# A change to a kernel

A Trainium2 kernel in raw Bass. Each change is traced through the code before it is run; then its result is given, and at the end why.

## The inputs

From the reference program:

~~~python
D_MODEL = 1024
BATCH = 1
SEQ = 512
DEPTH = 2
CHUNK = 64
N_MIXERS = 3
DEEPNORM_ALPHA = (2 * DEPTH) ** 0.25
DEEPNORM_BETA = (8 * DEPTH) ** -0.25
LN_EPS = 1e-5
RMS_EPS = 1e-6
NEG_INF = -1e30
GLA_HEADS = 4
GLA_DK = D_MODEL // 2 // GLA_HEADS
GLA_DV = D_MODEL // GLA_HEADS
GLA_GATE_RANK = 16
GLA_TAU = 16.0
GLA_HK = GLA_HEADS * GLA_DK
GLA_HV = GLA_HEADS * GLA_DV
RPA_HEADS = 16
RPA_HEAD_DIM = D_MODEL // RPA_HEADS
RPA_LEFT_CHUNKS = 8
RPA_BAND = (RPA_LEFT_CHUNKS + 1) * CHUNK
RPA_MAX_REL = 128
MLA_HEADS = 8
MLA_NOPE = 128
MLA_ROPE = 64
MLA_V = 128
MLA_Q_RANK = 384
MLA_KV_RANK = 256
MLA_QK = MLA_NOPE + MLA_ROPE
ROPE_BASE = 10000.0
Q_BLOCK = 128
FFN_HIDDEN = -(-8 * D_MODEL // (3 * 256)) * 256
N_GLA = len(range(0, DEPTH, N_MIXERS))
N_RPA = len(range(1, DEPTH, N_MIXERS))
N_MLA = len(range(2, DEPTH, N_MIXERS))
kernel_name = "hybrid_gla_chunkrel_mla_deepnorm"
_drawn_inputs = setup_inputs
def setup_inputs(seed: int = 0) -> dict:
    key = jax.random.key(seed)
    ks = jax.random.split(key, 20)
    D = D_MODEL
    gla_cols = 2 * GLA_HK + 2 * GLA_HV + GLA_GATE_RANK
    mla_cols = MLA_Q_RANK + MLA_KV_RANK + MLA_ROPE
    return {
        "x": jax.random.normal(ks[0], (BATCH, SEQ, D), jnp.float32),
        "gla_w_in": _w(ks[1], (N_GLA, D, gla_cols), D),
        "gla_w_gate_up": _w(ks[2], (N_GLA, GLA_GATE_RANK, GLA_HK), GLA_GATE_RANK),
        "gla_b_gate": 0.1 * jax.random.normal(ks[3], (N_GLA, GLA_HK), jnp.float32),
        "gla_norm_g": 1.0 + 0.02 * jax.random.normal(ks[4], (N_GLA, GLA_HV), jnp.float32),
        "gla_w_out": _w(ks[5], (N_GLA, GLA_HV, D), GLA_HV, DEEPNORM_BETA),
        "rpa_w_in": _w(ks[6], (N_RPA, D, 3 * D), D),
        "rpa_rel_bias": 0.5 * jax.random.normal(ks[7], (N_RPA, RPA_HEADS, 2 * RPA_MAX_REL + 1), jnp.float32),
        "rpa_w_out": _w(ks[8], (N_RPA, D, D), D, DEEPNORM_BETA),
        "mla_w_in": _w(ks[9], (N_MLA, D, mla_cols), D),
        "mla_q_norm_g": 1.0 + 0.02 * jax.random.normal(ks[10], (N_MLA, MLA_Q_RANK), jnp.float32),
        "mla_kv_norm_g": 1.0 + 0.02 * jax.random.normal(ks[11], (N_MLA, MLA_KV_RANK), jnp.float32),
        "mla_w_uq": _w(ks[12], (N_MLA, MLA_Q_RANK, MLA_HEADS * MLA_QK), MLA_Q_RANK),
        "mla_w_ukv": _w(ks[13], (N_MLA, MLA_KV_RANK, MLA_HEADS * (MLA_NOPE + MLA_V)), MLA_KV_RANK),
        "mla_w_out": _w(ks[14], (N_MLA, MLA_HEADS * MLA_V, D), MLA_HEADS * MLA_V, DEEPNORM_BETA),
        "ffn_w_in": _w(ks[15], (DEPTH, D, 2 * FFN_HIDDEN), D),
        "ffn_w_out": _w(ks[16], (DEPTH, FFN_HIDDEN, D), FFN_HIDDEN, DEEPNORM_BETA),
        "ln_g": 1.0 + 0.02 * jax.random.normal(ks[17], (DEPTH, 2, D), jnp.float32),
        "ln_b": 0.02 * jax.random.normal(ks[18], (DEPTH, 2, D), jnp.float32),
    }
def setup_inputs(seed=0):
    import zlib
    import numpy as np
    out = dict(_drawn_inputs(seed))
    spreads = {}
    factors = {'gla_b_gate': 6.384, 'gla_norm_g': 8.0, 'rpa_rel_bias': 2.886}
    for name, (base, spread) in spreads.items():
        noise = np.random.default_rng([zlib.crc32(name.encode()), seed]).standard_normal(out[name].shape)
        drawn = base * np.exp(spread * noise) if base else spread * noise
        out[name] = __import__('jax').numpy.asarray(drawn.astype(out[name].dtype))
    for name, factor in factors.items():
        out[name] = (out[name] * factor).astype(out[name].dtype)
    return out
~~~

## The kernel

This version passes the check below. Parts that the changes do not touch are left out, as marked.

~~~python
from contextlib import ExitStack
import numpy as np
import concourse.bass as bass
from concourse import mybir
F32 = mybir.dt.float32
F32R = mybir.dt.float32r
I32 = mybir.dt.int32
ALU = mybir.AluOpType
ACT = mybir.ActivationFunctionType
AX = mybir.AxisListType
P = 128
D_MODEL = 1024
SEQ = 512
DEPTH = 2
CHUNK = 64
ALPHA = (2 * DEPTH) ** 0.25
LN_EPS = 1e-5
NEG_INF = -1e30
KD = D_MODEL // P
TILES = SEQ // P
HALF = 512
CHUNKS = SEQ // CHUNK
GLA_HEADS = 4
GLA_DK = D_MODEL // 2 // GLA_HEADS
GLA_DV = D_MODEL // GLA_HEADS
# ... lines 26 to 30 left out
RPA_D = D_MODEL // RPA_HEADS
# ... lines 32 to 34 left out
FFN = -(-8 * D_MODEL // (3 * 256)) * 256
# ... lines 36 to 51 left out
TAIL = 4
def build_program(nc, a):
    ctx = ExitStack()
    with ctx:
        place = [(nc.sbuf_base + 31) // 32 * 32]
        def sb_at(name, shape, dt, offset):
            return nc.alloc_sbuf_tensor_at("s_" + name, shape, dt, offset=offset)
        def sb(name, shape, dt=F32):
            size = 4
            for s in shape[1:]:
                size *= s
            at = place[0]
            place[0] += (size + 31) // 32 * 32
            return sb_at(name, shape, dt, at)
        def sem(name):
            return ctx.enter_context(nc.semaphore(name))
        raw = sb("raw", [P, RAWS, 2, SLAB])
        w_hi = sb("w_hi", [P, RING, SLAB], F32R)
        w_lo = sb("w_lo", [P, RING, SLAB], F32R)
        t_hi = sb("t_hi", [P, KD, SEQ], F32R)
        t_lo = sb("t_lo", [P, KD, SEQ], F32R)
        h = sb("h", [P, TILES, D_MODEL])
        gb_at = place[0]
        ln_gb = sb("ln_gb", [P, 2, D_MODEL])
        region = place[0]
        a_hi = sb("a_hi", [P, KF, SEQ], F32R)
        a_lo = sb("a_lo", [P, KF, SEQ], F32R)
        region_end = place[0]
        gate_at = place[0]
        gate_s = sb("gate_s", [P, 2, SEQ])
        prod_at = place[0]
        prod = sb("prod", [P, 2, SEQ])
        prod_end = place[0]
# ... lines 85 to 90 stand in the diff
        rstd = sb("rstd", [P, TILES])
        bn_o = sb("bn_o", [P, TILES, GLA_HEADS, 6])
        mv_o = sb("mv_o", [P, TILES, GLA_HEADS, 2])
        var_eps_o = sb("var_eps_o", [P, TILES, GLA_HEADS])
        rstd_o = sb("rstd_o", [P, TILES, GLA_HEADS])
        shift_o = sb("shift_o", [P, TILES, GLA_HEADS])
        decay = sb("decay", [P, GLA_HEADS * CHUNKS])
        b_gate = sb("b_gate", [P, GLA_HEADS])
        far_bias = sb("far_bias", [P, RPA_HEADS])
        UNITS = RPA_HEADS * TILES
        neg_max = sb("neg_max", [P, UNITS])
        row_sum = sb("row_sum", [P, UNITS])
        inv_sum = sb("inv_sum", [P, UNITS])
        def carve(start, end):
            at = [start]
            def get(name, shape, dt=F32):
                size = 4
                for s in shape[1:]:
                    size *= s
                t = sb_at(name, shape, dt, at[0])
                at[0] += size
                assert at[0] <= end, name
                return t
            return get, at
        get, at = carve(region, region_end)
        g_v = get("g_v", [P, TILES, D_MODEL])
        g_q = get("g_q", [P, GLA_HEADS, SEQ])
        g_ki = get("g_ki", [P, GLA_HEADS, SEQ])
        g_ke = get("g_ke", [P, GLA_HEADS, SEQ])
        rg_at = at[0]
        g_rg = get("g_rg", [P, TILES, D_MODEL])
        on_at = at[0]
        g_on = get("g_on", [P, TILES, D_MODEL])
        kt_at = at[0]
        g_kt = get("g_kt", [P, 2, GLA_HK])
        g_state = get("g_state", [P, 2, GLA_HEADS, GLA_DV])
        g_am = get("g_am", [P, 2, GLA_HEADS * P])
        get, _ = carve(rg_at, region_end)
        wg_hi = get("wg_hi", [P, KD, P], F32R)
        wg_lo = get("wg_lo", [P, KD, P], F32R)
        wg_raw = get("wg_raw", [P, KD, GLA_RANK])
        get, _ = carve(on_at, region_end)
        x_t = get("x_t", [P, KD, SEQ])
        get, _ = carve(on_at, region_end)
        g_e = get("g_e", [P, GLA_HEADS, SEQ])
        g_c = get("g_c", [P, GLA_HEADS, SEQ])
        get, _ = carve(kt_at, region_end)
        g_low = get("g_low", [GLA_RANK, SEQ])
# ... lines 139 to 144 stand in the diff
        r_k_hi = get("r_k_hi", [P, 2, 2, SEQ], F32R)
        r_k_lo = get("r_k_lo", [P, 2, 2, SEQ], F32R)
        r_b = get("r_b", [P, 2, 2, 2 * P])
        pt_hi = get("pt_hi", [P, TILES * (TILES + 1), P], F32R)
        pt_lo = get("pt_lo", [P, TILES * (TILES + 1), P], F32R)
        r_o = get("r_o", [P, RPA_PAIRS - 1, SEQ])
        r_half = get("r_half", [P, SEQ])
        get, _ = carve(gb_at, region)
        r_p = get("r_p", [P, 4, SEQ])
        assert place[0] <= nc.sbuf_usable_end, (place[0], nc.sbuf_usable_end)
        bank = [ctx.enter_context(nc.psum_tensor(f"bank{i}", [P, HALF], F32)) for i in range(8)]
        raw_full = [sem(f"raw_full{i}") for i in range(RAWS)]
        first_full = [sem(f"first_full{i}") for i in range(4)]
        first_hi = sem("first_hi")
        first_lo = sem("first_lo")
        hi_done = sem("hi_done")
        lo_done = sem("lo_done")
        slab_done = sem("slab_done")
        consts = sem("consts")
        x_full = [sem(f"x_full{i}") for i in range(3)]
        x_hi = sem("x_hi")
        x_lo = sem("x_lo")
        h_full = sem("h_full")
        small_full = sem("small_full")
        gb_full = sem("gb_full")
        dve_step = sem("dve_step")
        pool_step = sem("pool_step")
        act_step = sem("act_step")
# ... lines 173 to 178 stand in the diff
        turned_hi = [sem(f"turned_hi{n}") for n in range(4)]
        turned_lo = [sem(f"turned_lo{n}") for n in range(4)]
        silu_done = [sem(f"silu_done{n}") for n in range(2)]
        prod_done = [sem(f"prod_done{n}") for n in range(2)]
        a_hi_done = [sem(f"a_hi_done{n}") for n in range(2)]
        a_lo_done = [sem(f"a_lo_done{n}") for n in range(2)]
        tok_done = [sem(f"tok_done{n}") for n in range(3)]
        tok_out = [sem(f"tok_out{n}") for n in range(3)]
        wg_ready = sem("wg_ready")
        low_done = sem("low_done")
        low_out = sem("low_out")
        up_done = sem("up_done")
        abs_done = sem("abs_done")
        min_done = sem("min_done")
        log_done = sem("log_done")
        cum_done = sem("cum_done")
        rest_done = sem("rest_done")
        exps_done = sem("exps_done")
        rg_done = sem("rg_done")
        qk_scaled = sem("qk_scaled")
        zeroed = sem("zeroed")
        ke_turned = sem("ke_turned")
        ke_out = sem("ke_out")
        sc_done = sem("sc_done")
        sc_masked = sem("sc_masked")
        upd_done = sem("upd_done")
        state_done = sem("state_done")
        intra_done = sem("intra_done")
        inter_done = sem("inter_done")
# ... lines 208 to 241 left out
        LN_BANKS = [[(6, 7), (2, 3), (4, 5), (0, 1)], [(4, 5), (0, 1), (2, 3), (6, 7)],
# ... lines 243 to 259 left out
        def _(sp):
            def load_pair(pair, slot):
                sp.dma_start(raw[:, slot, :, :], a["stream"][pair]).then_inc(raw_full[slot], 16)
            for j in range(2):
                cols = slice(j * HALF, (j + 1) * HALF)
                sp.dma_start(raw[:, 0, 0, cols], a["stream"][0][:, 0, cols]).then_inc(first_full[2 * j], 16)
# ... lines 266 to 276 left out
            with sp.Fori(1, SLABS // (2 * RAWS)) as i:
                for slot in range(RAWS):
                    sp.wait_ge(hi_done, i * (2 * RAWS) + (2 * slot + 2 - 2 * RAWS))
                    sp.wait_ge(lo_done, i * (2 * RAWS) + (2 * slot + 2 - 2 * RAWS))
                    load_pair(i * RAWS + slot, slot)
            for t in range(TILES - 1):
                sp.wait_ge(normed[3], t + 1)
                sp.dma_start(a["out"][t * P:(t + 1) * P, :], h[:, t, :]).then_inc(out_full, 16)
            for half in range(2):
                sp.wait_ge(normed[3], TILES + half)
                cols = slice(half * HALF, (half + 1) * HALF)
                sp.dma_start(a["out"][(TILES - 1) * P:, cols], h[:, TILES - 1, cols]).then_inc(out_full, 16)
            sp.wait_ge(out_full, 16 * (TILES + 1))
        @block.scalar
        def _(act):
            def split_hi(n, i=None):
# ... lines 293 to 297 left out
                if n >= RING:
                    act.wait_ge(slab_done, more * RING + (n - RING + 1))
                nc.scalar.activation(w_hi[:, n % RING, :], raw[:, pair % RAWS, n % 2, :],
                                     ACT.Copy).then_inc(hi_done, 2 if n == 1 else 1)
            def turned_high(which, t, banks):
                for half in range(2):
                    act.wait_ge(turned[which], 2 * t + half + 1)
                    nc.scalar.activation(
                        t_hi[:, 4 * half:4 * half + 4, t * P:(t + 1) * P],
                        bank[banks[t][half]][:, :].rearrange("p (k c) -> p k c", k=4),
                        ACT.Copy).then_inc(turned_hi[which], 1)
            def load_gb(n):
                if n > 0:
                    act.wait_ge(normed[n - 1], TILES)
                act.dma_start(ln_gb[:, :, :], a["ln_gb"][n].partition_broadcast(P)).then_inc(gb_full, 16)
            def token_major(which, n0, bank_of, copy_out):
                for half in range(2):
                    for k in range(KD // 2):
                        n = n0 + half * (KD // 2) + k
                        split_hi(n + RING)
                    for t in range(TILES):
                        if t < TILES - 1:
                            act.wait_ge(tok_done[which], half * (TILES - 1) + t + 1)
                        else:
                            act.wait_ge(slab_done, n0 + (half + 1) * (KD // 2))
                        copy_out(half, t, bank[bank_of(half, t)]).then_inc(tok_out[which], 1)
            def out_projection(n0, slabs, ln):
                banks = LN_BANKS[ln]
                for k in range(slabs - TAIL):
# ... lines 327 to 332 stand in the diff
                split_hi(behind + 1)
                turned_high(ln, 1, banks)
                split_hi(behind + 2)
                split_hi(behind + 3)
                turned_high(ln, 2, banks)
                turned_high(ln, 3, banks)
            def feed_forward(f, n0):
                def body(i, first):
                    for c in range(2):
                        act.wait_ge(slab_done, i * RING + (n0 + 2 * c + 1))
                        if not first:
                            act.wait_ge(prod_done[f], i * 2 + (c - 1))
                        nc.scalar.activation(gate_s[:, c, :], bank[GATE_BANKS[f][c]][:, :], ACT.Silu).then_inc(silu_done[f], 1)
                        split_hi(n0 + 2 * c + RING, i)
                        split_hi(n0 + 2 * c + 1 + RING, i)
                        act.wait_ge(prod_done[f], i * 2 + (c + 1))
                        nc.scalar.activation(a_hi[:, bass.ds(i * 2 + c, 1), :], prod[:, bass.ds(c, 1), :],
                                             ACT.Copy).then_inc(a_hi_done[f], 1)
                body(0, True)
                with act.Fori(1, KF // 2) as i:
                    body(i, False)
            for j in range(2):
                cols = slice(j * HALF, (j + 1) * HALF)
                act.wait_ge(first_full[2 * j], 16)
                nc.scalar.activation(w_hi[:, 0, cols], raw[:, 0, 0, cols], ACT.Copy).then_inc(first_hi, 1)
                act.wait_ge(first_full[2 * j + 1], 16)
                nc.scalar.activation(t_hi[:, j, :], x_t[:, j, :], ACT.Copy).then_inc(first_hi, 1)
            act.wait_ge(first_hi, 4)
            for i in range(3):
# ... lines 362 to 373 left out
            for hd in range(GLA_HEADS):
                act.wait_ge(up_done, hd + 1)
                nc.scalar.activation(g_e[:, hd, :], bank[hd][:, :], ACT.Abs, bias=b_gate[:, hd:hd + 1]).then_inc(abs_done, 1)
# ... lines 377 to 379 left out
            nc.scalar.activation(g_e[:, :, :], g_e[:, :, :], ACT.Ln, bias=1.0).then_inc(log_done, 1)
# ... lines 381 to 389 left out
            for half in range(2):
# ... lines 391 to 394 left out
                for t in range(TILES):
                    if t < TILES - 1:
                        act.wait_ge(tok_done[1], half * (TILES - 1) + t + 1)
                    else:
                        act.wait_ge(slab_done, GLA_R + (half + 1) * (KD // 2))
# ... lines 400 to 408 left out
            def normalise_o(t):
                act.wait_ge(shift_done, t + 1)
                for hd in range(GLA_HEADS):
# ... lines 412 to 415 left out
                    last = nc.scalar.activation(g_on[:, t, hd * GLA_DV:(hd + 1) * GLA_DV], o, ACT.Identity,
                                                bias=shift_o[:, t, hd:hd + 1], scale=rstd_o[:, t, hd:hd + 1])
# ... lines 418 to 447 left out
            def k_high(p, hd):
                act.wait_ge(slab_done, RPA_KQ + 2 * p + 1)
# ... lines 450 to 457 left out
            def q_high(p, hd):
                act.wait_ge(slab_done, RPA_KQ + 2 * p + 2)
                rows = own_half(hd)
                nc.scalar.activation(r_q[rows, p % 2, hd, :], bank[1][rows, :], ACT.Copy, scale=RPA_D ** -0.5).then_inc(q_hi_done, 1)
            def head_half(hd):
# ... lines 463 to 465 left out
                own, other = own_half(hd % 2), other_half(hd % 2)
                nc.scalar.activation(r_half[own, :], bank[6 + hd % 2][other, :], ACT.Copy).then_inc(o_half, 1)
# ... lines 468 to 489 left out
            def pair_high(p):
                if p == 0:
                    act.wait_ge(slab_done, RPA_OUT)
# ... lines 493 to 499 left out
            act.wait_ge(normed[1], TILES)
            for s in range(UNITS + 2):
                p, step, t = s // (2 * TILES), s % (2 * TILES), s % TILES
                if s < UNITS:
# ... lines 504 to 506 left out
                    nc.scalar.activation(r_p[:, s % 4, 0:(t + 1) * P], bank[2 + s % 2][:, 0:(t + 1) * P], ACT.Exp,
                                         bias=neg_max[:, s:s + 1], accum_out=row_sum[:, s:s + 1]).then_inc(exp_done, 1)
# ... lines 509 to 526 left out
                    load_bias(p + 1)
                if 0 <= s - PAIR_HIGH < RPA_PAIRS - 2:
                    pair_high(s - PAIR_HIGH)
                if s == UNITS - 2:
                    pair_high(RPA_PAIRS - 2)
            act.wait_ge(p_turned, UNITS)
            load_gb(2)
            head_half(RPA_HEADS - 2)
            last_pair_high(0)
            head_half(RPA_HEADS - 1)
            last_pair_high(1)
            out_projection(RPA_OUT, KD, 2)
            load_gb(3)
            feed_forward(1, FFN_IN[1])
            out_projection(FFN_OUT[1], KF, 3)
        @block.gpsimd
        def _(pool):
            steps = [0]
            def own(ins):
                steps[0] += 1
                ins.then_inc(pool_step, 1)
                pool.wait_ge(pool_step, steps[0])
            def split_lo(n, i=None):
                if n >= SLABS:
                    return
                more = 0 if i is None else i
                pair = n // 2
                pool.wait_ge(hi_done, more * RING + (n + 1))
                nc.gpsimd.tensor_tensor(w_lo[:, n % RING, :], raw[:, pair % RAWS, n % 2, :],
# ... lines 556 to 563 stand in the diff
                    split_lo(n0 + k + RING)
                behind = n0 + slabs - TAIL + RING
                ln_rstd(ln, 0)
                ln_rstd(ln, 1)
                split_lo(behind)
                ln_rstd(ln, 2)
                split_lo(behind + 1)
                split_lo(behind + 2)
                ln_rstd(ln, 3)
                split_lo(behind + 3)
            def feed_forward(n0):
                with pool.Fori(0, KF // 2) as i:
                    for c in range(RING):
                        split_lo(n0 + c + RING, i)
            nc.gpsimd.memset(ident[:, :], 0.0).then_inc(consts, 1)
            nc.gpsimd.memset(causal[:, :, :], 1.0).then_inc(consts, 1)
            nc.gpsimd.memset(minus_half[:, :], -0.5).then_inc(consts, 1)
            nc.gpsimd.memset(keep[:, :], 1.0).then_inc(consts, 1)
            pool.wait_ge(consts, 4)
            nc.gpsimd.affine_select(out=ident[:, :], in_=ident[:, :], compare_op=ALU.not_equal, fill=1.0, base=0,
                                    pattern=[[-1, P]], channel_multiplier=1).then_inc(consts, 1)
            nc.gpsimd.affine_select(out=causal[:, :, :], in_=causal[:, :, :], compare_op=ALU.is_ge, fill=0.0, base=0,
                                    pattern=[[0, GLA_HEADS], [1, P]], channel_multiplier=-1).then_inc(consts, 1)
            pool.wait_ge(consts, 6)
            nc.gpsimd.memset(causal[0:CHUNK, :, CHUNK:P], 0.0).then_inc(consts, 1)
            nc.gpsimd.memset(keep[:, :].rearrange("p (c i) -> p c i", i=CHUNK)[:, :, 0:1], 0.0).then_inc(consts, 1)
            pool.wait_ge(first_lo, 4)
            for n in range(1, RING):
                split_lo(n)
            for n in range(GLA_V, GLA_R):
                split_lo(n + RING)
            for half in range(2):
                for k in range(KD // 2):
                    split_lo(GLA_R + half * (KD // 2) + k + RING)
                for t in range(TILES):
                    cols = slice(half * HALF, (half + 1) * HALF)
                    pool.wait_ge(tok_out[1], half * TILES + t + 1)
                    nc.gpsimd.tensor_tensor(g_rg[:, t, cols], g_rg[:, t, cols], norm_g[:, cols], ALU.mult).then_inc(rg_done, 1)
            for n in range(GLA_QK, GLA_OUT):
                split_lo(n + RING)
            for t in range(TILES):
                pool.wait_ge(o_stats, t + 1)
                own(nc.gpsimd.tensor_scalar(var_eps_o[:, t, :], mv_o[:, t, :, 1], LN_EPS, None, ALU.add))
# ... lines 607 to 612 left out
            def bias_relative(p):
                pool.wait_ge(bias_full[p % 2], 32 * (p // 2 + 1))
                for hd in range(2):
                    own(nc.gpsimd.tensor_scalar(r_b[:, p % 2, hd, :], r_b[:, p % 2, hd, :],
# ... lines 617 to 622 left out
            bias_relative(1)
            for p in range(1, RPA_PAIRS - 1):
                split_lo(RPA_KQ + 2 * p + RING)
                split_lo(RPA_KQ + 2 * p + 1 + RING)
                bias_relative(p + 1)
            split_lo(RPA_OUT + RING - 2)
            for p in range(RPA_PAIRS - 1):
                pool.wait_ge(o_hi, p + 1)
                nc.gpsimd.tensor_tensor(t_lo[:, p, :], r_o[:, p, :], t_hi[:, p, :].bitcast(F32), ALU.subtract).then_inc(o_lo, 1)
                if p == 0:
                    split_lo(RPA_OUT + RING - 1)
            out_projection(RPA_OUT, KD, 2)
            feed_forward(FFN_IN[1])
            out_projection(FFN_OUT[1], KF, 3)
        @block.vector
        def _(dve):
            steps = [0]
            def own(ins):
                steps[0] += 1
                ins.then_inc(dve_step, 1)
                dve.wait_ge(dve_step, steps[0])
            def turned_low(which, t, banks):
                for half in range(2):
                    dve.wait_ge(turned_hi[which], 2 * t + half + 1)
                    nc.vector.tensor_tensor(
                        t_lo[:, 4 * half:4 * half + 4, t * P:(t + 1) * P],
                        bank[banks[t][half]][:, :].rearrange("p (k c) -> p k c", k=4),
                        t_hi[:, 4 * half:4 * half + 4, t * P:(t + 1) * P].bitcast(F32),
                        ALU.subtract).then_inc(turned_lo[which], 1)
# ... lines 652 to 680 stand in the diff
                residual(1)
                normalise(1)
                if ln < 3:
                    turned_low(ln, 0, banks)
                residual(2)
                if ln < 3:
                    turned_low(ln, 1, banks)
                normalise(2)
                residual(3)
                normalise(3)
                if ln < 3:
                    turned_low(ln, 2, banks)
                    turned_low(ln, 3, banks)
            def feed_forward(f, n0):
                def body(i):
                    for c in range(2):
                        dve.wait_ge(slab_done, i * RING + (n0 + 2 * c + 2))
                        dve.wait_ge(silu_done[f], i * 2 + (c + 1))
                        nc.vector.tensor_tensor(prod[:, c, :], gate_s[:, c, :], bank[UP_BANKS[f][c]][:, :], ALU.mult).then_inc(prod_done[f], 1)
                        dve.wait_ge(a_hi_done[f], i * 2 + (c + 1))
                        nc.vector.tensor_tensor(a_lo[:, bass.ds(i * 2 + c, 1), :], prod[:, bass.ds(c, 1), :],
                                                a_hi[:, bass.ds(i * 2 + c, 1), :].bitcast(F32), ALU.subtract).then_inc(a_lo_done[f], 1)
                body(0)
                with dve.Fori(1, KF // 2) as i:
                    body(i)
            for j in range(2):
                cols = slice(j * HALF, (j + 1) * HALF)
                dve.wait_ge(first_hi, 2 * j + 1)
                nc.vector.tensor_tensor(w_lo[:, 0, cols], raw[:, 0, 0, cols], w_hi[:, 0, cols].bitcast(F32),
# ... lines 710 to 725 left out
            for hd in range(GLA_HEADS):
# ... lines 727 to 730 left out
                nc.vector.tensor_scalar(g_c[:, hd, :], bank[hd][:, :], b_gate[:, hd:hd + 1], 0.0, ALU.add, ALU.min).then_inc(min_done, 1)
            dve.wait_ge(min_done, GLA_HEADS)
            dve.wait_ge(log_done, 1)
            own(nc.vector.tensor_tensor(g_c[:, :, :], g_c[:, :, :], g_e[:, :, :], ALU.subtract))
            dve.wait_ge(consts, 8)
            for hd in range(GLA_HEADS):
                nc.vector.tensor_tensor_scan(g_c[:, hd, :], keep[:, :], g_c[:, hd, :], 0.0, ALU.mult, ALU.add).then_inc(cum_done, 1)
# ... lines 738 to 743 left out
            for hd in range(GLA_HEADS):
                b_q, b_k = bank[4 + 2 * (hd % 2)], bank[5 + 2 * (hd % 2)]
                dve.wait_ge(slab_done, GLA_QK + 2 * hd + 1)
                nc.vector.scalar_tensor_tensor(out=g_q[:, hd, :], in0=b_q[:, :], scalar=GLA_DK ** -0.5, in1=g_q[:, hd, :],
                                               op0=ALU.mult, op1=ALU.mult).then_inc(qk_scaled, 1)
                dve.wait_ge(slab_done, GLA_QK + 2 * hd + 2)
                nc.vector.tensor_tensor(g_ke[:, hd, :], b_k[:, :], g_ke[:, hd, :], ALU.mult).then_inc(qk_scaled, 1)
                nc.vector.tensor_tensor(g_ki[:, hd, :], b_k[:, :], g_ki[:, hd, :], ALU.mult).then_inc(qk_scaled, 1)
# ... lines 752 to 757 left out
            def update_state(c):
# ... lines 759 to 765 left out
                banks = (6, 7) if c % 2 == 0 else (2, 3)
                for hd in range(GLA_HEADS):
                    new = g_state[:, (c + 1) % 2, hd, :]
                    upd = bank[banks[hd // 2]][:, (hd % 2) * GLA_DV:(hd % 2 + 1) * GLA_DV]
                    if c == 0:
                        last = nc.vector.tensor_copy(new, upd)
                    else:
                        last = nc.vector.scalar_tensor_tensor(
                            out=new, in0=g_state[:, c % 2, hd, :], scalar=decay[:, hd * CHUNKS + c:hd * CHUNKS + c + 1],
                            in1=upd, op0=ALU.mult, op1=ALU.add)
# ... lines 776 to 778 left out
            def gate_o(t):
# ... lines 780 to 782 left out
                nc.vector.tensor_tensor(g_on[:, t, :], g_on[:, t, :], g_rg[:, t, :], ALU.mult).then_inc(y_done, 1)
            mask_scores(0)
            for t in range(TILES):
# ... lines 786 to 803 left out
                own(last)
# ... lines 805 to 810 left out
                nc.vector.scalar_tensor_tensor(out=shift_o[:, t, :], in0=mv_o[:, t, :, 0], scalar=-1.0,
                                               in1=rstd_o[:, t, :], op0=ALU.mult, op1=ALU.mult).then_inc(shift_done, 1)
# ... lines 813 to 823 left out
            def q_low(p, hd):
                rows = own_half(hd)
                dve.wait_ge(q_hi_done, 2 * p + hd + 1)
                nc.vector.scalar_tensor_tensor(out=r_q[other_half(hd), p % 2, hd, :], in0=bank[1][rows, :],
                                               scalar=RPA_D ** -0.5, in1=r_q[rows, p % 2, hd, :].bitcast(F32),
                                               op0=ALU.mult, op1=ALU.subtract).then_inc(q_lo_done, 1)
            def add_bias(s):
# ... lines 831 to 837 left out
                nc.vector.tensor_tensor(blk, blk, r_b[:, p % 2, hd, 2 * P - near:2 * P], ALU.add).then_inc(s_biased, 1)
# ... lines 839 to 845 left out
            def scale_weights(s):
                dve.wait_ge(inverted, s + 1)
                w = r_p[:, s % 4, 0:(s % TILES + 1) * P]
                nc.vector.tensor_scalar(w, w, inv_sum[:, s:s + 1], None, ALU.mult).then_inc(p_scaled, 1)
# ... lines 850 to 855 left out
            def head_sum(hd):
# ... lines 857 to 860 left out
                nc.vector.tensor_tensor(r_o[rows, p % (RPA_PAIRS - 1), :], bank[6 + hd % 2][rows, :], r_half[rows, :],
                                        ALU.add).then_inc(o_summed, 1)
# ... lines 863 to 905 left out
        def _(pe):
            def three(out, l_hi, l_lo, r_hi, r_lo, start, stop, skip=False):
                nc.tensor.matmul(out, l_hi, r_hi, start=start, stop=False, skip_group_check=skip)
                nc.tensor.matmul(out, l_hi, r_lo, start=False, stop=False, skip_group_check=skip)
                return nc.tensor.matmul(out, l_lo, r_hi, start=False, stop=stop, skip_group_check=skip)
            def columns_piece(n, b, ks, toks=slice(0, SEQ)):
                s = n % RING
                for k in ks:
                    cols = slice(k * P, (k + 1) * P)
                    last = three(bank[b][:, toks], w_hi[:, s, cols], w_lo[:, s, cols], t_hi[:, k, toks], t_lo[:, k, toks],
                                 k == 0, k == KD - 1)
                return last
            def token_major(which, n0, bank_of, free=None, behind_ln=None):
                def part(half, kk, t, js=range(2)):
                    n = n0 + half * (KD // 2) + kk
                    for j in js:
                        k = 2 * kk + j
                        toks = slice(t * P, (t + 1) * P)
                        cols = slice(j * HALF, (j + 1) * HALF)
                        last = three(bank[bank_of(half, t)][:, :], t_hi[:, k, toks], t_lo[:, k, toks],
                                     w_hi[:, n % RING, cols], w_lo[:, n % RING, cols], k == 0, k == KD - 1)
                    if kk == KD // 2 - 1 and t < TILES - 1:
                        last.then_inc(tok_done[which], 1)
                    return last
                for half in range(2):
                    groups = [(0, 1), (2, 3)] if half == 0 and behind_ln is not None else [(0, 1, 2, 3)]
                    for g, tiles in enumerate(groups):
                        for kk in range(KD // 2):
                            n = n0 + half * (KD // 2) + kk
                            if which == 0 and n == n0:
                                for j in range(2):
                                    pe.wait_ge(first_lo, 2 * j + 2)
                                    for t in tiles:
                                        last = part(half, kk, t, (j,))
                                last.then_inc(slab_done, 1)
                                continue
                            if g == 0:
                                pe.wait_ge(lo_done, n + 1)
                            if which == 0 and half == 0:
                                pe.wait_ge(x_lo, kk)
                            for t in tiles:
# ... lines 947 to 950 left out
                                last = part(half, kk, t)
                            if g == len(groups) - 1:
                                last.then_inc(slab_done, 1)
                            elif kk in (1, 2):
                                turn_normed(behind_ln, kk + 1)
            def turn(which, t, src, banks):
                for half in range(2):
                    for k in range(4):
                        last = nc.tensor.transpose(bank[banks[t][half]][:, k * P:(k + 1) * P],
                                                   src[:, t, (4 * half + k) * P:(4 * half + k + 1) * P], ident[:, :])
                    last.then_inc(turned[which], 1)
            def turn_normed(ln, t):
                pe.wait_ge(normed[ln], t + 1)
                turn(ln, t, h, LN_BANKS[ln])
            def out_part(n0, slabs, l_hi, l_lo, ln, k, t, halves=range(2)):
                toks = slice(t * P, (t + 1) * P)
                s = (n0 + k) % RING
                for half in halves:
                    cols = slice(half * HALF, (half + 1) * HALF)
                    last = three(bank[LN_BANKS[ln][t][half]][:, :], l_hi[:, k, toks], l_lo[:, k, toks],
                                 w_hi[:, s, cols], w_lo[:, s, cols], k == 0, k == slabs - 1)
                return last
            def out_projection(n0, slabs, l_hi, l_lo, ln, ready, free, first=None, beside=None, early=False):
                def part(k, t):
                    return out_part(n0, slabs, l_hi, l_lo, ln, k, t)
                groups = [(0, 1), (2, 3)] if first else [(0, 1, 2, 3)]
                for g, tiles in enumerate(groups):
                    for k in range(slabs - TAIL):
                        if g == 0:
                            pe.wait_ge(lo_done, n0 + k + 1)
                            ready(k)
                        for t in tiles:
                            if early and t == 0:
                                continue
                            if k == 0:
                                free(t)
                            last = part(k, t)
                        if g == len(groups) - 1:
# ... lines 989 to 1012 stand in the diff
                for g in range(2):
                    pe.wait_ge(turned_lo[ln], 4 * g + 4)
                    for c in range(RING):
                        if g == 0:
                            pe.wait_ge(lo_done, n0 + c + 1)
                        last = columns_piece(n0 + c, bank_of(c), range(KD), slice(g * 2 * P, (g + 1) * 2 * P))
                        if g == 1:
                            last.then_inc(slab_done, 1)
                        elif c in (1, 2):
                            turn_normed(ln, c + 1)
                with pe.Fori(1, KF // 2) as i:
                    for c in range(RING):
                        pe.wait_ge(lo_done, i * RING + (n0 + c + 1))
                        pe.wait_ge((prod_done if c % 2 else silu_done)[f], i * 2 + (c // 2 - 1))
                        columns_piece(n0 + c, bank_of(c), range(KD)).then_inc(slab_done, 1)
            token_major(0, GLA_V, lambda half, t: 4 * half + t)
            pe.wait_ge(wg_ready, 2)
            pe.wait_ge(tok_out[0], 1)
            for k in range(KD):
                last = three(bank[0][:, :], wg_hi[:, k, :], wg_lo[:, k, :], t_hi[:, k, :], t_lo[:, k, :], k == 0, k == KD - 1)
            last.then_inc(low_done, 1)
            pe.wait_ge(low_out, 1)
            pe.wait_ge(small_full, 64)
            pe.wait_ge(tok_out[0], TILES)
            for hd in range(GLA_HEADS):
                nc.tensor.matmul(bank[hd][:, :], w_up[:, hd * GLA_DK:(hd + 1) * GLA_DK], g_low[:, :],
                                 start=True, stop=True).then_inc(up_done, 1)
            def r_free(half, t):
# ... lines 1041 to 1046 left out
            for hd in range(GLA_HEADS):
                for is_k in range(2):
                    n = GLA_QK + 2 * hd + is_k
                    pe.wait_ge(lo_done, n + 1)
# ... lines 1051 to 1054 left out
                    columns_piece(n, 4 + 2 * (hd % 2) + is_k, range(KD)).then_inc(slab_done, 1)
# ... lines 1056 to 1067 left out
            def updates(c):
                t, rows = c // 2, slice((c % 2) * CHUNK, (c % 2 + 1) * CHUNK)
                banks = (6, 7) if c % 2 == 0 else (2, 3)
                for hd in range(GLA_HEADS):
                    last = nc.tensor.matmul(bank[banks[hd // 2]][:, (hd % 2) * GLA_DV:(hd % 2 + 1) * GLA_DV],
# ... lines 1073 to 1135 left out
            out_projection(GLA_OUT, KD, t_hi, t_lo, 0, lambda k: None, gla_out_free, TAIL, gla_beside)
# ... lines 1137 to 1151 left out
            def kq_piece(n, is_q, k, p):
                if k == 0:
                    pe.wait_ge(lo_done, n + 1)
# ... lines 1155 to 1159 left out
                if k == KD - 1:
                    last.then_inc(slab_done, 1)
# ... lines 1162 to 1206 left out
            for s in range(UNITS + 1):
# ... lines 1208 to 1221 left out
                if first >= 0:
                    k = first // 2
                    pe.wait_ge(lo_done, RPA_OUT + k + 1)
# ... lines 1225 to 1228 left out
                    out_part(RPA_OUT, KD, t_hi, t_lo, 2, k, 0, (first % 2,))
# ... lines 1230 to 1243 left out
            out_projection(RPA_OUT, KD, t_hi, t_lo, 2, rpa_out_ready, rpa_out_free, TAIL, rpa_beside, early=True)
# ... lines 1245 to 1255 left out
def kernel(x, gla_w_in, gla_w_gate_up, gla_b_gate, gla_norm_g, gla_w_out,
# ... lines 1257 to 1269 left out
    stream = np.concatenate(
# ... lines 1271 to 1273 left out
        + [_token_major(r_in[:, 2 * D_MODEL:]),
           _paired(_columns(r_in[:, D_MODEL:2 * D_MODEL]), _columns(r_in[:, :D_MODEL])), _rows(np.asarray(rpa_w_out)[0])]
# ... lines 1276 to 1278 left out
    last = rel[:, 2 * RPA_MAX_REL:]
    arrays = {
# ... lines 1281 to 1289 left out
        "ln_gb": np.ascontiguousarray(np.stack([np.asarray(ln_g), np.asarray(ln_b)], axis=2).reshape(2 * DEPTH, 2, D_MODEL)),
# ... lines 1291 to 1294 left out
    aps["out"] = nc.dram_tensor("out", (SEQ, D_MODEL), F32, kind="ExternalOutput").ap()
    build_program(nc, aps)
    r = run_bass_kernel_spmd(nc, [arrays], core_ids=[0])
    return r.results[0]["out"].reshape(1, SEQ, D_MODEL)
~~~

## The check

Each version is built for the chip and then run in the instruction-level simulator with its race detector on. The run must end, and the outputs must be finite and agree with the reference within bounds. A version can fail by a data race, a semaphore race, a deadlock, NaN or inf, wrong values, a read of memory that it has not written, or a refusal by the build. The simulator fills memory that was never written with NaN and refuses most reads of bytes that still belong to an earlier tile.

## Change 1, to the kernel above

~~~diff
--- before.py
+++ after.py
@@ -85,6 +85,9 @@
         ident = sb("ident", [P, P])
         causal = sb("causal", [P, GLA_HEADS, P])
         minus_half = sb("minus_half", [P, GLA_HEADS])
+        half_sum = sb("half_sum", [P, TILES, 2])
+        neg_mean = sb("neg_mean", [P, TILES])
+        sq_sum = sb("sq_sum", [P, TILES])
         bn = sb("bn", [P, TILES, 12])
         mv = sb("mv", [P, TILES, 2])
         var_eps = sb("var_eps", [P, TILES])
@@ -139,6 +142,8 @@
         w_up = get("w_up", [GLA_RANK, GLA_HK])
         norm_g = sb_at("norm_g", [P, D_MODEL], F32, gate_at)
         keep = sb_at("keep", [P, SEQ], F32, prod_at)
+        squared = sb_at("squared", [P, D_MODEL], F32, gate_at)
+        centred = sb_at("centred", [P, D_MODEL], F32, prod_at)
         get, _ = carve(region, prod_end)
         r_v = get("r_v", [P, TILES, RPA_HEADS, 2, RPA_D], F32R)
         r_q = get("r_q", [P, 2, 2, SEQ], F32R)
@@ -173,6 +178,8 @@
         out_full = sem("out_full")
         acc_done = [sem(f"acc_done{n}") for n in range(4)]
         stats = [sem(f"stats{n}") for n in range(4)]
+        mean_done = sem("mean_done")
+        squares = sem("squares")
         rstd_done = [sem(f"rstd_done{n}") for n in range(4)]
         normed = [sem(f"normed{n}") for n in range(4)]
         turned = [sem(f"turned{n}") for n in range(4)]
@@ -327,6 +334,10 @@
                     split_hi(n0 + k + RING)
                 behind = n0 + slabs - TAIL + RING
                 if ln == 3:
+                    for t in range(TILES):
+                        act.wait_ge(mean_done, t + 1)
+                        nc.scalar.activation(squared[:, :], h[:, t, :], ACT.Square, bias=neg_mean[:, t:t + 1],
+                                             accum_out=sq_sum[:, t:t + 1]).then_inc(squares, 1)
                     return
                 turned_high(ln, 0, banks)
                 split_hi(behind)
@@ -556,8 +567,12 @@
                                         w_hi[:, n % RING, :].bitcast(F32), ALU.subtract
                                         ).then_inc(lo_done, 2 if n == 1 else 1)
             def ln_rstd(ln, t):
-                pool.wait_ge(stats[ln], t + 1)
-                own(nc.gpsimd.tensor_scalar(var_eps[:, t:t + 1], mv[:, t, 1:2], LN_EPS, None, ALU.add))
+                if ln == 3:
+                    pool.wait_ge(squares, t + 1)
+                    own(nc.gpsimd.tensor_scalar(var_eps[:, t:t + 1], sq_sum[:, t:t + 1], 1.0 / D_MODEL, LN_EPS, ALU.mult, ALU.add))
+                else:
+                    pool.wait_ge(stats[ln], t + 1)
+                    own(nc.gpsimd.tensor_scalar(var_eps[:, t:t + 1], mv[:, t, 1:2], LN_EPS, None, ALU.add))
                 nc.gpsimd.tensor_tensor(rstd[:, t:t + 1], var_eps[:, t:t + 1], minus_half[:, 0:1], ALU.pow).then_inc(rstd_done[ln], 1)
             def out_projection(n0, slabs, ln):
                 for k in range(slabs - TAIL):
@@ -652,29 +667,46 @@
             def layer_norm(ln, n_end):
                 banks = LN_BANKS[ln]
                 def residual(t):
-                    dve.wait_ge(acc_done[ln], t + 1)
+                    if t < TILES - 1 or ln == 3:
+                        dve.wait_ge(acc_done[ln], t + 1)
+                    else:
+                        dve.wait_ge(slab_done, n_end)
                     if ln == 0 and t == 0:
                         dve.wait_ge(h_full, 16)
                     for half in range(2):
-                        if t == TILES - 1 and half == 1:
+                        if ln == 3 and t == TILES - 1 and half == 1:
                             dve.wait_ge(slab_done, n_end)
                         cols = slice(half * HALF, (half + 1) * HALF)
+                        if ln == 3:
+                            own(nc.vector.scalar_tensor_tensor(out=h[:, t, cols], in0=h[:, t, cols], scalar=ALPHA,
+                                                               in1=bank[banks[t][half]][:, :], op0=ALU.mult, op1=ALU.add,
+                                                               accum_out=half_sum[:, t, half:half + 1]))
+                            continue
                         own(nc.vector.scalar_tensor_tensor(out=h[:, t, cols], in0=h[:, t, cols], scalar=ALPHA,
                                                            in1=bank[banks[t][half]][:, :], op0=ALU.mult, op1=ALU.add))
                         own(nc.vector.bn_stats(bn[:, t, 6 * half:6 * half + 6], h[:, t, cols]))
+                    if ln == 3:
+                        nc.vector.tensor_scalar(neg_mean[:, t:t + 1], half_sum[:, t, 0:1], half_sum[:, t, 1:2], -1.0 / D_MODEL,
+                                                ALU.add, ALU.mult).then_inc(mean_done, 1)
+                        own(nc.vector.tensor_scalar(mv[:, t, 0:1], half_sum[:, t, 0:1], half_sum[:, t, 1:2], 1.0 / D_MODEL,
+                                                    ALU.add, ALU.mult))
+                        return
                     ins = nc.vector.bn_aggr(mv[:, t, :], bn[:, t, :])
                     ins.then_inc(stats[ln], 1)
                     dve.wait_ge(stats[ln], t + 1)
                 def normalise(t):
                     if t == 0:
                         dve.wait_ge(gb_full, 16 * (ln + 1))
-                    own(nc.vector.scalar_tensor_tensor(out=h[:, t, :], in0=h[:, t, :], scalar=mv[:, t, 0:1],
+                    mid = centred[:, :] if ln == 3 else h[:, t, :]
+                    if ln == 3 and t > 0:
+                        dve.wait_ge(normed[ln], t)
+                    own(nc.vector.scalar_tensor_tensor(out=mid, in0=h[:, t, :], scalar=mv[:, t, 0:1],
                                                        in1=ln_gb[:, 0, :], op0=ALU.subtract, op1=ALU.mult))
                     dve.wait_ge(rstd_done[ln], t + 1)
                     parts = 2 if ln == 3 and t == TILES - 1 else 1
                     for part in range(parts):
                         cols = slice(part * D_MODEL // parts, (part + 1) * D_MODEL // parts)
-                        nc.vector.scalar_tensor_tensor(out=h[:, t, cols], in0=h[:, t, cols], scalar=rstd[:, t:t + 1],
+                        nc.vector.scalar_tensor_tensor(out=h[:, t, cols], in0=mid[:, cols], scalar=rstd[:, t:t + 1],
                                                        in1=ln_gb[:, 1, cols], op0=ALU.mult, op1=ALU.add).then_inc(normed[ln], 1)
                 residual(0)
                 normalise(0)
@@ -989,24 +1021,20 @@
                             last.then_inc(slab_done, 1)
                         else:
                             beside(k)
-                for t in range(TILES - 1):
-                    for k in range(slabs - TAIL, slabs):
-                        if t == 0:
-                            pe.wait_ge(lo_done, n0 + k + 1)
-                            ready(k)
-                        last = part(k, t)
-                        if k == slabs - TAIL // 2 - 1 and t == 2 and ln < 3:
-                            turn_normed(ln, 0)
-                    last.then_inc(acc_done[ln], 1)
-                for half in range(2):
-                    for k in range(slabs - TAIL, slabs):
-                        last = out_part(n0, slabs, l_hi, l_lo, ln, k, TILES - 1, (half,))
-                        if half == 1:
-                            last.then_inc(slab_done, 1)
-                    if half == 0:
-                        last.then_inc(acc_done[ln], 1)
-                        if ln < 3:
-                            turn_normed(ln, 1)
+                for t in range(TILES):
+                    halves = [(0,), (1,)] if ln == 3 and t == TILES - 1 else [(0, 1)]
+                    for cols in halves:
+                        for k in range(slabs - TAIL, slabs):
+                            if t == 0:
+                                pe.wait_ge(lo_done, n0 + k + 1)
+                                ready(k)
+                            last = out_part(n0, slabs, l_hi, l_lo, ln, k, t, cols)
+                            if t == TILES - 1 and 1 in cols:
+                                last.then_inc(slab_done, 1)
+                            if k == slabs - TAIL // 2 - 1 and t >= 2 and ln < 3:
+                                turn_normed(ln, t - 2)
+                        if t < TILES - 1 or cols == (0,):
+                            last.then_inc(acc_done[ln], 1)
             def feed_forward(f, n0, ln):
                 def bank_of(c):
                     return (UP_BANKS if c % 2 else GATE_BANKS)[f][c // 2]
~~~

### Trace

1. Hunks in order.
- SBUF adds `half_sum` [P,4,2], `neg_mean` [P,4], `sq_sum` [P,4].
- `squared` aliases `gate_s` at `gate_at`; `centred` aliases `prod` at `prod_at`.
- New semaphores are `mean_done` and `squares`.
- For `ln == 3` the scalar engine runs four Square activations before `return`.
- For `ln == 3` gpsimd `ln_rstd` waits on `squares` and reads `sq_sum`.
- Vector `residual` changes its waits for t=3 when ln<3, and takes sums by `accum_out` when ln is 3. `normalise` goes through `mid`.
- The tensor engine's tail loop is rewritten: `acc_done`, `slab_done` and the placing of `turn_normed`.

2. Space. With `RING` and `TAIL` 4, `SLAB` 1024 and `RAWS` 2 (both ring sizes stand in left-out lines), the large buffers are raw 16384, w 32768, t 32768, h 16384, ln_gb 8192, a 90112 (KF = 22), gate and prod 8192. They sum to 204800. The small ones, with 32-byte rounding, sum to 512+2048+32+192+32+32+32+384+128+64+64+64+128+32+64+768 = 4576. The new three take 32+32+32 = 96. The total is 209472, against about 212992 by the Trainium skill's SBUF page (224 KiB less 16 KiB of descriptor scratch). About 3.5 KiB remain, less the unseen `sbuf_base`. The growth fits on these sizes.
Each alias needs 1024*4 = 4096 bytes, and `gate_s` and `prod` are each 2*512*4 = 4096. No spill.

3. Is `gate_s` free when `squared` is first written? Its last reader is the vector multiply that increments `prod_done[f]`. The scalar engine executed `act.wait_ge(prod_done[f], i * 2 + (c + 1))` for the last c, so that read had completed. Closed.

4. Is `prod` free when `centred` is first written? One reader is the scalar copy to `a_hi`; the vector engine waited for it with `dve.wait_ge(a_hi_done[f], ...)`. The other is the vector's own subtraction into `a_lo`. It is earlier on the same queue, and many `own` waits on later instructions stand between. The skill calls the vector queue strict FIFO, and a DRAIN holds the next operation until the pipe empties. The `ready` for this projection, presumably a wait on `a_lo_done`, is in left-out lines. The order stands on the printed `own` waits.

5. Last layer norm, tile 0. `residual(0)` waits `acc_done[3]` >= 1. Each half computes h*ALPHA + bank under `own`, with a sum into `half_sum[:, 0, half]`. Since `op1` is add, the accumulator is a sum of outputs whether it follows op1 or always adds. The operands are one SBUF tensor, one PSUM tensor and an immediate, within the limit of one PSUM tensor input.
Then `neg_mean` = (s0+s1)*(-1/1024), after both `own` waits, and increments `mean_done` to 1. One pointer scalar with one immediate is legal, as the `b_gate` operation's form shows. `mv[:, 0, 0:1]` gets the positive mean under `own`.

6. Scalar engine, t=0: after `mean_done` >= 1 it computes Square(h + neg_mean), sum to `sq_sum`. An ACTIVATE is func(scale*in+bias) with a per-partition bias and an accumulator, so this is the sum of squared deviations. gpsimd then forms `sq_sum`/1024 + eps and raises it to -0.5. That is the population variance that `bn_aggr` gave, so the values agree. The four `ln_rstd` calls run t = 0, 1, 2, 3, and the intervening `split_lo` calls at or above SLABS return.

7. Does `normalise(0)` overwrite h while the scalar engine reads it? Its first operation reads h and writes `centred`, so both engines only read h. The second writes h after `dve.wait_ge(rstd_done[ln], t + 1)`, which follows `squares` >= 1, the completion of the Square. This is exactly what the detour through `centred` buys.

8. Do successive Squares collide on `squared`? The Square for t=1 waits `mean_done` >= 2. That comes from `residual(1)`, after `normalise(0)` waited on `rstd_done[3]` >= 1, which followed `squares` >= 1. The same holds at t=2 (`normalise(1)` first) and t=3. The writes are therefore chained, not merely queued.

9. `centred` reuse: for t=1 the write waits `normed[3]` >= 1, the completion of the last reader; at t=3 it waits >= 3. In tile 3 the two parts only read it. For t=0 step 4 applies. Within a tile, `own` completes the write before `mid[:, cols]` is read. Output DMAs still follow `normed[3]` at 1, 2, 3, 4, 5.

10. Tensor engine, ln=3. Tiles 0-2 run `halves = [(0, 1)]` and increment `acc_done` to 3. Tile 3 runs (0,), giving `acc_done` 4, then (1,), incrementing `slab_done` on each of four k. The vector waits `acc_done` >= 4 for half 0 and `n_end` for half 1. Same counts as before; `ready(k)` is still asked once, at t=0. No transposes here.

11. Tensor engine, ln<3, slabs=8: tail k = 4..7. Tiles 0, 1 and 2 each add one `acc_done`. Tile 3 adds none, since `cols == (0,)` is false for (0, 1), and its four k add four `slab_done`. Does a wait for `acc_done` 4 survive? The vector's condition `t < TILES - 1 or ln == 3` sends t=3 to `slab_done` >= `n_end`, and both halves of every k precede that last increment. No other printed wait names `acc_done`; left-out ones cannot be judged.

12. Transposes: k = 8-2-1 = 5. At t=2, k=5 tile 0 is turned; at t=3, k=5 tile 1 is turned. Each is turned once, and tiles 2 and 3 remain in the following stage. They write the banks of tiles 0 and 1, while the open groups are in those of tiles 2 and 3; for ln 0 that is (6,7) and (2,3) against (4,5) and (0,1). Separate banks mean `has_written` bits are untouched. The old values in those banks were read before `normed` reached 1 and 2.

13. Deadlock around the turn of tile 1? The tensor engine stops at t=3, k=5 until `normed[ln]` >= 2. That needs `residual(1)` (`acc_done` 2, already given), `rstd_done` 2 (gpsimd runs `ln_rstd(ln, 1)` before `split_lo(behind)`) and `normalise(1)`. None waits on later tensor work; `turned_low(ln, 0, banks)` comes after `normalise(1)`.
The scalar engine's `split_hi(behind)` and `split_hi(behind + 1)` need `slab_done` for k=4 and k=5 of tile 3. Both matmuls are issued before the turn, and `turned_high(ln, 1, banks)` follows. The vector's `residual(2)` needs `acc_done` 3, `turned_low(1)` needs that turn, and `residual(3)` needs k=7, after which nothing blocks. Free of a cycle.

14. Does an early `slab_done` let weights be overwritten? Tile 3 is the last reader of each tail slab, and the increment sits on the last of its matmuls over both halves. Safe. After the tail, the feed-forward stage still waits `turned_lo` >= 4 and its bank use follows the same `normed` counts.

15. Semaphores: `mean_done` is incremented only by the vector engine and `squares` only by the scalar engine; `stats[3]` loses its increments together with its printed wait in `ln_rstd`.

16. Weighing: no fault appears. The riskiest new access is the in-place write of h beside the scalar engine's Square read, closed by `dve.wait_ge(rstd_done[ln], t + 1)` through `pool.wait_ge(squares, t + 1)`. The remaining doubt lies in builder support for `accum_out` on `scalar_tensor_tensor` and in left-out waits. The forecast is a pass.

Verdict before the run: it passes the check (chance of passing: 87 in 100).

### Result

The version passed the check.

## Why change 1 passed

A near version failed with a data race:

~~~text
RaceCondition: Single-core race (core 0)
WRITE(s_h_54) without proper synchronization with prior op READ(s_h_54) which is Activation instruction #624, but this WRITE is only synchronized with Activation instructions through #623.
Prior Instruction I-1402 : ACT Activation wait:S[mean_done]>=1 out=[dt.float32@s_squared_100_set:[[2048, 128], [1, 1024]], dt.float32@s_sq_sum_65_set:[[4, 128], [1, 1]]] in=[dt.float32@s_h_54_set:[[4096, 128], [1, 1024]], dt.float32@s_neg_mean_64_set:[[4, 128], [1, 1]], 1, 0] func=ActivationFunctionType.Square  update:S[squares]++1
[cut]
~~~

From that version to this one:

~~~diff
--- before.py
+++ after.py
@@ -143,5 +143,6 @@
         norm_g = sb_at("norm_g", [P, D_MODEL], F32, gate_at)
         keep = sb_at("keep", [P, SEQ], F32, prod_at)
-        squared = sb_at("squared", [P, 2, D_MODEL], F32, gate_at)
+        squared = sb_at("squared", [P, D_MODEL], F32, gate_at)
+        centred = sb_at("centred", [P, D_MODEL], F32, prod_at)
         get, _ = carve(region, prod_end)
         r_v = get("r_v", [P, TILES, RPA_HEADS, 2, RPA_D], F32R)
@@ -336,5 +337,5 @@
                     for t in range(TILES):
                         act.wait_ge(mean_done, t + 1)
-                        nc.scalar.activation(squared[:, t % 2, :], h[:, t, :], ACT.Square, bias=neg_mean[:, t:t + 1],
+                        nc.scalar.activation(squared[:, :], h[:, t, :], ACT.Square, bias=neg_mean[:, t:t + 1],
                                              accum_out=sq_sum[:, t:t + 1]).then_inc(squares, 1)
                     return
@@ -697,5 +698,8 @@
                     if t == 0:
                         dve.wait_ge(gb_full, 16 * (ln + 1))
-                    own(nc.vector.scalar_tensor_tensor(out=h[:, t, :], in0=h[:, t, :], scalar=mv[:, t, 0:1],
+                    mid = centred[:, :] if ln == 3 else h[:, t, :]
+                    if ln == 3 and t > 0:
+                        dve.wait_ge(normed[ln], t)
+                    own(nc.vector.scalar_tensor_tensor(out=mid, in0=h[:, t, :], scalar=mv[:, t, 0:1],
                                                        in1=ln_gb[:, 0, :], op0=ALU.subtract, op1=ALU.mult))
                     dve.wait_ge(rstd_done[ln], t + 1)
@@ -703,5 +707,5 @@
                     for part in range(parts):
                         cols = slice(part * D_MODEL // parts, (part + 1) * D_MODEL // parts)
-                        nc.vector.scalar_tensor_tensor(out=h[:, t, cols], in0=h[:, t, cols], scalar=rstd[:, t:t + 1],
+                        nc.vector.scalar_tensor_tensor(out=h[:, t, cols], in0=mid[:, cols], scalar=rstd[:, t:t + 1],
                                                        in1=ln_gb[:, 1, cols], op0=ALU.mult, op1=ALU.add).then_inc(normed[ln], 1)
                 residual(0)
~~~

The place where it could most easily have broken is the vector engine's write to `h[:, t, :]` while the scalar engine's Square for the same tile still reads it.

The near version's message reports exactly that. A WRITE of `s_h_54` is unsynchronised with Activation #624, the Square waiting `mean_done` >= 1, and is ordered only with Activations through #623. The message as cut does not name the writer. Likely it is the first operation of `normalise(0)`, which there had `out=h[:, t, :]` and stood before `dve.wait_ge(rstd_done[ln], t + 1)`.

In this version that operation writes `mid`, which is `centred` for `ln == 3`, so both engines only read `h`. The write to `h` comes in the second operation, after the `rstd_done` wait. That wait follows `pool.wait_ge(squares, t + 1)`, and `squares` is raised by the Square itself.

The new buffer brings its own hazard, closed by `dve.wait_ge(normed[ln], t)` before it is refilled. `squared` shrinks to one slot because `centred` takes the bytes of `prod`.

The deciding rule comes from the message; the skill's overview also calls unsynchronised access by two engines a real hazard. The near version on a chip is not run.

The trace in hindsight. The forecast was right. Step 7 decided it, and step 9 closed the reuse of `centred`.

Step 11 is false in "ln<3, slabs=8": the printed calls give `KD` for ln 0 and 2 only. Norm 1 likely follows the first feed-forward with `KF` = 22, its call being left out; the tail is then k = 18..21 and the turn of steps 12 and 13 falls at k = 19, not 5. The argument is unchanged.

Step 16 is false in "in-place write of h": for `ln == 3` that write takes `in0=mid[:, cols]`.

Step 2 rests on left-out ring sizes and base, step 4 partly on an unseen `ready`, and step 6's returns on unseen slab numbers. The pass settles that the build accepts `accum_out` on `scalar_tensor_tensor`, that the space fits and that the unseen waits hold in the simulator.

To carry over. When a statistic moves to a second engine that reads a tile while the first engine begins normalising it, check that the first write to that tile stands behind a wait fed by the reader's completion. Check also that any scratch buffer used to postpone the write waits for its last reader.
